# A change to a kernel

A Trainium2 kernel in Tile. Each change is traced through the code before it is run; then its result is given, and at the end why.

## The inputs

From the reference program:

~~~python
D_MODEL = 1024
BATCH = 1
SEQ = 256
DEPTH = 2
CTX_LEN = 256
GRID_W = 64
N_MIXERS = 4
Q_BLOCK = 128
ROPE_THETA = 10000.0
NORM_EPS = 1e-6
N_MOD = 9
D_FF = 2816
NEG_INF = -1e30
DA_QK_DIM = 64
DA_HEADS = D_MODEL // (2 * DA_QK_DIM)
DA_V_DIM = 2 * DA_QK_DIM
DA_QKV = 2 * DA_HEADS * 2 * DA_QK_DIM + DA_HEADS * DA_V_DIM
GA_HEAD_DIM = 128
GA_HEADS = D_MODEL // GA_HEAD_DIM
GA_KV_HEADS = 2
MLA_HEADS = 16
MLA_Q_RANK = 256
MLA_KV_RANK = 128
MLA_NOPE_DIM = 64
MLA_ROPE_DIM = 32
MLA_V_DIM = 64
SWA_HEAD_DIM = 64
SWA_HEADS = D_MODEL // SWA_HEAD_DIM
SWA_KV_HEADS = 2
WINDOW = 128
BAND = Q_BLOCK + 2 * WINDOW
DEPTH_2 = 1
HEAD_DIM = 64
DSA_GROUPS = ((128, 1), (512, 4), (2048, 16))
DSA_HEADS_PER_GROUP = 4
DSA_HEADS = DSA_HEADS_PER_GROUP * len(DSA_GROUPS)
MOBA_HEADS = 8
MOBA_BLOCK = 256
MOBA_TOPK = 3
MOBA_Q_CHUNK = 64
D_FF_2 = ((8 * D_MODEL // 3 + 127) // 128) * 128
DSA_WIDTH = DSA_HEADS * HEAD_DIM
MOBA_WIDTH = MOBA_HEADS * HEAD_DIM
EPS = 1e-6
NEG = -1e30
def setup_inputs(seed=0):
    out = dict(first_inputs(seed))
    for name, value in second_inputs(seed + 1).items():
        if name != "x":
            out[name + "_2"] = value
    return out
def setup_inputs(seed=0):
    import zlib
    import numpy as np
    out = dict(_drawn_inputs(seed))
    spreads = {}
    factors = {'da_subln': 4.321,
     'ga_q_norm': 8.0,
     'ga_k_norm': 8.0,
     'norm_ffn1_2': 8.0,
     'norm_mix_2': 8.0,
     'norm_ffn2_2': 23.447,
     'norm_final_2': 8.123}
    for name, (base, spread) in spreads.items():
        noise = np.random.default_rng([zlib.crc32(name.encode()), seed]).standard_normal(out[name].shape)
        drawn = base * np.exp(spread * noise) if base else spread * noise
        out[name] = __import__('jax').numpy.asarray(drawn.astype(out[name].dtype))
    for name, factor in factors.items():
        out[name] = (out[name] * factor).astype(out[name].dtype)
    return out
~~~

## The kernel

This version passes the check below. Parts that the changes do not touch are left out, as marked.

~~~python
from contextlib import ExitStack
import concourse.bass as bass
import concourse.tile as tile
from concourse import mybir
from concourse._compat import with_exitstack
F32 = mybir.dt.float32
F32R = mybir.dt.float32r
AF = mybir.ActivationFunctionType
ALU = mybir.AluOpType
AX = mybir.AxisListType
P = 128
D = 1024
KB = D // P
S = 256
DFF = 2816
NJ = DFF // P
EPS = 1e-6
GA_SCALE = 128.0 ** -0.5
N_RAW = 5
N_WS = 8
N_SCR = 6
N_ARENA = 34
class Split:
    def __init__(self, pool, tag, name, nblk, width):
        self.width = width
        self.kpu = 1024 // width
        n = -(-nblk // self.kpu)
        self.hi = [pool.tile([P, self.kpu, width], F32R, tag=tag, name=f"{name}_h{i}") for i in range(n)]
        self.lo = [pool.tile([P, self.kpu, width], F32R, tag=tag, name=f"{name}_l{i}") for i in range(n)]
    def at(self, which, k, c0=0, c1=None):
        u = (self.hi if which == 0 else self.lo)[k // self.kpu]
        return u[:, k % self.kpu, c0:(self.width if c1 is None else c1)]
class Rec:
    pass
class Order:
    def __init__(self):
        self.todo = []
    def add(self, due, fn):
        self.todo.append((due, len(self.todo), fn))
    def steps(self, due, steps):
        for dt, fn in steps:
            self.add(due + dt, fn)
    def issue(self):
        for _, _, fn in sorted(self.todo, key=lambda x: x[:2]):
            fn()
class Kern:
    def __init__(self, ctx, tc, a):
# ... lines 48 to 50 left out
        ep = lambda **kw: ctx.enter_context(tc.tile_pool(**kw))
# ... lines 52 to 60 left out
    def nm(self, s):
        self.n += 1
        return f"{s}{self.n}"
    def ps(self):
        return self.psp.tile([P, 512], F32, tag="ps", name=self.nm("ps"))
    def unit(self, shape, dt=F32):
        return self.ar.tile(shape, dt, tag="u", name=self.nm("u"))
    def scr(self, shape):
        return self.scrp.tile(shape, F32, tag="scr", name=self.nm("scr"))
    def small(self, n):
        return self.sm.tile([P, n], F32, tag=f"sm{n}", name=self.nm("sm"))
    def asplit(self, nblk, width):
        return Split(self.ar, "u", self.nm("s"), nblk, width)
    def split(self, hi, lo, src):
        self.nc.scalar.activation(hi, src, AF.Copy)
        self.nc.vector.tensor_tensor(lo, src, hi.bitcast(F32), ALU.subtract)
    def split_scaled(self, hi, lo, src, scale):
        self.nc.scalar.activation(hi, src, AF.Copy, scale=scale)
        self.nc.vector.scalar_tensor_tensor(lo, src, scale, hi.bitcast(F32), ALU.mult, ALU.subtract)
    def mm3(self, out, lhi, llo, rhi, rlo, start, stop):
        mm = self.nc.tensor.matmul
        mm(out, lhi, rhi, start=start, stop=False)
        mm(out, lhi, rlo, start=False, stop=False)
        mm(out, llo, rhi, start=False, stop=stop)
    def wdma(self, src, shape):
        raw = self.rawp.tile(shape, F32, tag="raw", name=self.nm("raw"))
        self.nc.sync.dma_start(raw, src)
        return raw
    def wsplit(self, raw, arena=False):
        shape = raw.shape
        if arena:
            hi, lo = self.unit(shape, F32R), self.unit(shape, F32R)
        else:
            hi = self.wsp.tile(shape, F32R, tag="ws", name=self.nm("wh"))
            lo = self.wsp.tile(shape, F32R, tag="ws", name=self.nm("wl"))
        self.split(hi, lo, raw)
        return hi, lo
    def wload(self, src, shape, arena=False):
        return self.wsplit(self.wdma(src, shape), arena)
    def wdma256(self, w, c0):
        return [
            self.wdma(w[512 * x:512 * x + 512, c0:c0 + 256].rearrange("(k p) c -> p k c", p=P), [P, 4, 256])
            for x in range(2)
        ]
    def wcols(self, w, c0, nk=KB):
        return self.wload(w[:, c0:c0 + P].rearrange("(k p) c -> p k c", p=P), [P, nk, P])
    def wrows(self, w, k, arena=False):
        return self.wload(w[k * P:(k + 1) * P, :], [P, D], arena)
    def wpair(self, w, kp, c0, n=512):
        return self.wload(
            w[kp * 256:(kp + 1) * 256, c0:c0 + n].rearrange("(k p) c -> p k c", p=P), [P, 2, n]
        )
    def setup(self):
        nc, a, cp = self.nc, self.a, self.cp
        self.ident = cp.tile([P, P], F32, name="ident")
        nc.sync.dma_start(self.ident, a["k_ident"])
        self.junk = cp.tile([P, 512], mybir.dt.bfloat16, name="junk")
        self.mhalf = cp.tile([P, 1], F32, name="mhalf")
        nc.vector.memset(self.mhalf, -0.5)
        cc = cp.tile([16, P], F32, name="cc")
        nc.sync.dma_start(cc[0:8, :], a["c"].rearrange("b (k p) -> (b k) p", p=P))
        nc.sync.dma_start(cc[8:16, :], a["c_ctx"].rearrange("(k p) -> k p", p=P))
        pt = self.ps()
        nc.tensor.transpose(pt[:, 0:16], cc, self.ident[0:16, 0:16])
        self.sc = cp.tile([P, KB, 32], F32, name="sc")
        nc.vector.memset(self.sc, 0.0)
        nc.scalar.activation(
            self.sc[:, :, 0:2], pt[:, 0:16].rearrange("p (s k) -> p k s", s=2), AF.Silu
        )
        self.adab = [self.cols(a["ada_b"][0].rearrange("(k p) -> k p", p=P), 72, "adab0")]
        self.ng = self.cols(a["norm_g"].rearrange("l n (k p) -> (l n k) p", p=P), 96, "ng")
        self.mods = [cp.tile([P, 72, 2], F32, name=f"mods{i}") for i in range(2)]
        self.amod = [cp.tile([P, 3, 2, KB], F32, name=f"amod{i}") for i in range(2)]
        self.gmod = [cp.tile([P, 3, 2, KB], F32, name=f"gmod{i}") for i in range(2)]
        self.sel = cp.tile([P, 2, 2], F32, name="sel")
        iv = self.ident.rearrange("p (h q r) -> p h q r", h=2, q=2)
        nc.vector.tensor_tensor(self.sel, iv[:, 0, :, 0:2], iv[:, 1, :, 0:2], ALU.add)
    def setup_late(self):
        nc, a, cp = self.nc, self.a, self.cp
        self.adab.append(self.cols(a["ada_b"][1].rearrange("(k p) -> k p", p=P), 72, "adab1"))
        n2 = cp.tile([24, P], F32, name="n2")
        for i, nme in enumerate(("norm_ffn1_2", "norm_mix_2", "norm_ffn2_2")):
            nc.scalar.dma_start(n2[8 * i:8 * i + 8, :], a[nme].rearrange("b (k p) -> (b k) p", p=P))
        self.n2 = self.cols(None, 24, "n2c", rows=n2)
    def cols(self, src, n, name, rows=None):
        nc = self.nc
        if rows is None:
            rows = self.scr([n, P])
            nc.scalar.dma_start(rows, src)
        pt = self.ps()
        nc.tensor.transpose(pt[:, 0:n], rows, self.ident[0:n, 0:n])
        t = self.cp.tile([P, n], F32, name=name)
        nc.vector.tensor_copy(t, pt[:, 0:n])
        return t
    def ada_group(self, i, gi):
        nc = self.nc
        w = self.a["ada_w"][i]
        ng = 4 if gi < 4 else 2
        pm = self.ps()
        for k in range(KB):
            for h in range(ng // 2):
                raw = self.rawp.tile([P, D], F32, tag="raw", name=self.nm("ada"))
# ... lines 163 to 192 left out
    def fill(self, n=1):
        while n and self.pending:
            if next(self.pending[0], self) is self:
                self.pending.pop(0)
            else:
                n -= 1
    def mod_a(self, i, j):
        for s in range(2):
            m = 3 * j + 1
            self.nc.vector.scalar_tensor_tensor(
                self.amod[i][:, j, s, :], self.mods[i][:, m * 8:m * 8 + 8, s], 1.0,
                self.ng[:, (6 * i + 2 * j) * 8:(6 * i + 2 * j) * 8 + 8], ALU.add, ALU.mult,
            )
    def mod_g(self, i, j):
        for s in range(2):
            m = 3 * j + 2
            self.nc.vector.scalar_tensor_tensor(
                self.gmod[i][:, j, s, :], self.mods[i][:, m * 8:m * 8 + 8, s],
                1.0 if j == 1 else 0.5,
                self.ng[:, (6 * i + 2 * j + 1) * 8:(6 * i + 2 * j + 1) * 8 + 8], ALU.mult, ALU.mult,
            )
    def bcast_rows(self, col):
        nc = self.nc
        g = self.unit([P, D])
        for h in range(2):
            pt = self.ps()
            for b in range(4):
                k = 4 * h + b
                nc.tensor.transpose(
                    pt[:, b * P:(b + 1) * P], col[:, k:k + 1].to_broadcast([P, P]), self.ident
                )
            nc.scalar.activation(g[:, h * 512:(h + 1) * 512], pt, AF.Copy)
        return g
    def half_squares(self, src, ss):
        self.nc.scalar.activation(self.junk, src, AF.Square, scale=1.0 / 32, accum_out=ss)
    def rstd(self, ss):
        nc = self.nc
        v, r = self.small(1), self.small(1)
        nc.vector.scalar_tensor_tensor(v, ss[:, 0:1], EPS, ss[:, 1:2], ALU.add, ALU.add)
        nc.gpsimd.tensor_tensor(r, v, self.mhalf, ALU.pow)
        return r
    def rstd_of(self, ss, n, width):
        nc = self.nc
        v = self.small(width)
        nc.vector.tensor_scalar(v, ss, 1.0 / n, EPS, ALU.mult, ALU.add)
        r = self.small(width)
        nc.gpsimd.tensor_tensor(r, v, self.mhalf[:, 0:1].to_broadcast([P, width]), ALU.pow)
        return r
    def gated(self, h, y, g, half):
        nc = self.nc
        st = Rec()
        st.yg = []
        def products(k):
            if k == 0:
                st.ss = self.small(2)
            t = self.scr([P, 512])
            nc.vector.tensor_tensor(t, y[k], g[:, k * 512:(k + 1) * 512], ALU.mult)
            self.half_squares(y[k], st.ss[:, k:k + 1])
            st.yg.append(t)
        def stat():
            st.r = self.rstd(st.ss)
        def add():
            for k in range(2):
                sl = slice(k * 512, (k + 1) * 512)
                nc.vector.scalar_tensor_tensor(h[:, sl], st.yg[k], st.r, h[:, sl], ALU.mult, ALU.add)
        return [(-half, lambda: products(0)), (0.0, lambda: products(1)), (1.6, stat), (2.6, add)], 3.9, 0.6
    def plain(self, h, y, half, w=0.5):
        def add(k):
            sl = slice(k * 512, (k + 1) * 512)
            self.nc.vector.scalar_tensor_tensor(h[:, sl], y[k], w, h[:, sl], ALU.mult, ALU.add)
        return [(-half, lambda: add(0)), (0.0, lambda: add(1))], 0.8, half
    def begin(self, lT, nk, nt, w, tail):
        c = Rec()
        c.lT, c.nk, c.nt, c.w, c.tail = lT, nk, nt, w, tail
        c.y = [None] * nt
        c.ws = {}
        c.done = set()
        return c
    def load_rows(self, c, ks, arena=False):
        for kk in ks:
            c.ws[kk] = self.wrows(c.w, kk, arena)
    def piece(self, c, t, ks, halves=(0, 1)):
        if c.y[t] is None:
            c.y[t] = [self.ps(), self.ps()]
        for hf in halves:
            sl = slice(hf * 512, (hf + 1) * 512)
            for k in ks:
                hi, lo = c.ws[k]
                self.mm3(c.y[t][hf], c.lT.at(0, k, t * P, (t + 1) * P), c.lT.at(1, k, t * P, (t + 1) * P),
                         hi[:, sl], lo[:, sl], k == 0, k == c.nk - 1)
                c.done.add((t, k))
    def contract(self, c, residual, nxt):
        nk, nt, tail = c.nk, c.nt, c.tail
        for k0 in range(0, nk - tail, 2):
            if k0 not in c.ws:
                self.load_rows(c, (k0, k0 + 1))
            for t in range(nt):
                if (t, k0) not in c.done:
                    self.piece(c, t, (k0, k0 + 1))
        ks = range(nk - tail, nk)
        self.load_rows(c, ks, arena=True)
        o = Order()
        step = 0.216 * 6 * tail
        for t in range(nt):
            for hf in range(2):
                o.add(step * (t + hf / 2), lambda t=t, hf=hf: self.piece(c, t, ks, (hf,)))
        done = []
        for t in range(nt):
            steps, took, half = residual(t, c.y[t], step / 2)
            o.steps(step * (t + 1) + 0.2, steps)
            done.append((step * (t + 1) + 0.2 + took, half))
        nxt.enter(o, done, step * nt)
        o.issue()
    def to_features(self, out_hi, out_lo, src, nb, scale=1.0):
        pt = self.ps().rearrange("p (b t) -> p b t", t=P)
        for b in range(nb):
            self.nc.tensor.transpose(pt[:, b, :], src[:, b * P:(b + 1) * P], self.ident)
        self.split_scaled(out_hi, out_lo, pt[:, 0:nb, :], scale)
    def transposed_probs(self, pT, p, t, nk):
        pt = self.ps().rearrange("p (b t) -> p b t", t=P)
        for b in range(nk):
            self.nc.tensor.transpose(pt[:, b, :], p[:, b * P:(b + 1) * P], self.ident)
        sl = slice(t * P, (t + 1) * P)
        self.split(pT[0][:, 0:nk, sl], pT[1][:, 0:nk, sl], pt[:, 0:nk, :])
    def pipeline(self, items, stages, lags):
        for step in range(len(items) + max(x for x in lags if x is not None)):
            for fn, lag in zip(stages, lags):
                if lag is None:
                    fn(step)
                elif 0 <= step - lag < len(items):
                    fn(items[step - lag])
class Phase:
    T = S
    def __init__(self, k):
        self.k = k
        self.nc = k.nc
        self.a = k.a
        self.nt = self.T // P
    def scale(self, s):
        raise NotImplementedError
    def bias(self, s):
        return None
    def stats(self, t, half=0.0):
        k, h = self.k, self.h[t]
        st = Rec()
        def squares(hf):
            if hf == 0:
                st.ss = k.small(2)
            k.half_squares(h[:, hf * 512:(hf + 1) * 512], st.ss[:, hf:hf + 1])
        def rstd():
            st.r = k.rstd(st.ss)
        def rows():
            self.xn[t] = k.unit([P, D])
            for hf in range(2):
                sl = slice(hf * 512, (hf + 1) * 512)
                self.nc.vector.tensor_scalar(self.xn[t][:, sl], h[:, sl], st.r, None, ALU.mult)
        return [(-half, lambda: squares(0)), (0.0, lambda: squares(1)), (1.0, rstd), (1.8, rows)], 2.8
    def turn(self, tiles, blocks):
        nc, k = self.nc, self.k
        w = P * len(tiles)
        s = tiles[0] // 2
        pt = k.ps()[:, 0:len(blocks) * w].rearrange("p (b t) -> p b t", t=w)
        for q, b in enumerate(blocks):
            for x, t in enumerate(tiles):
                nc.tensor.transpose(pt[:, q, x * P:(x + 1) * P], self.xn[t][:, b * P:(b + 1) * P], k.ident)
        A, B = self.scale(s), self.bias(s)
        c0 = tiles[0] * P
        for q, b in enumerate(blocks):
            hi, lo = self.xT.at(0, b, c0, c0 + w), self.xT.at(1, b, c0, c0 + w)
            if B is None:
                k.split_scaled(hi, lo, pt[:, q, :], A[:, b:b + 1])
            else:
                f = k.scr([P, w])
                nc.scalar.activation(f, pt[:, q, :], AF.Identity, scale=A[:, b:b + 1], bias=B[:, b:b + 1])
                nc.vector.tensor_copy(hi, f)
                nc.vector.tensor_tensor(lo, f, hi.bitcast(F32), ALU.subtract)
    def enter(self, o, done, t_end):
        self.xT = self.k.asplit(KB, self.T)
        self.xn = [None] * self.nt
        ready = []
        for t in range(self.nt):
            steps, took = self.stats(t, done[t][1])
            o.steps(done[t][0], steps)
            ready.append(done[t][0] + took)
        self.ready = ready
        if self.T == 512:
            for s in range(2):
                for kk in range(4):
                    o.add(ready[2 * s + 1] + 0.9 * kk,
                          lambda s=s, kk=kk: self.turn((2 * s, 2 * s + 1), (2 * kk, 2 * kk + 1)))
        else:
            for t in range(2):
                for kk in range(2):
                    o.add(ready[t] + 0.9 * kk, lambda t=t, kk=kk: self.turn((t,), range(4 * kk, 4 * kk + 4)))
        self.lead(o, t_end)
    def lead(self, o, t_end):
        pass
    def columns(self, p, w, t0, t1):
        hi, lo = w
        for b in range(KB):
            self.k.mm3(p[:, t0:t1], hi[:, b, :], lo[:, b, :],
                       self.xT.at(0, b, t0, t1), self.xT.at(1, b, t0, t1), b == 0, b == KB - 1)
    def tokens(self, pp, w, kp, tiles, n=512):
        hi, lo = w
        for t in tiles:
            for q in range(2):
                b = 2 * kp + q
                self.k.mm3(pp[t][:, 0:n], self.xT.at(0, b, t * P, (t + 1) * P), self.xT.at(1, b, t * P, (t + 1) * P),
                           hi[:, q, :], lo[:, q, :], b == 0, b == KB - 1)
class Modulated(Phase):
    def __init__(self, k, i, j):
        self.i, self.j = i, j
        super().__init__(k)
    def scale(self, s):
        return self.k.amod[self.i][:, self.j, s, :]
    def bias(self, s):
        m = 3 * self.j
        return self.k.mods[self.i][:, m * 8:m * 8 + 8, s]
    def gates(self):
        self.g = [self.k.bcast_rows(self.k.gmod[self.i][:, self.j, s, :]) for s in range(self.nout // 2)]
    def residual(self, t, y, half):
        return self.k.gated(self.h[t], y, self.g[t // 2], half)
class Ffn:
    def next_pair(self, q, jp):
        k = self.k
        w, c0 = (self.wg, self.wu)[q]
        self.w[q] = [k.wsplit(x) for x in k.wdma256(w, c0 + jp * 256)]
        self.p[q] = [k.ps(), k.ps()]
    def lead(self, o, t_end):
        if self.T == S:
            return self.lead_tokens(o, t_end)
        k = self.k
        self.begun = S
        self.w = [None, None]
        self.p = [[None, None] for _ in range(2)]
        def dma(q):
            if q == 0:
                self.raw = [None, None]
            w, c0 = (self.wg, self.wu)[q]
            self.raw[q] = k.wdma256(w, c0)
        def split(q):
            self.w[q] = [k.wsplit(x) for x in self.raw[q]]
            self.p[q] = [k.ps(), k.ps()]
        for q in range(2):
            o.add(t_end - 10 + q, lambda q=q: dma(q))
            o.add(t_end - 5 + 4 * q, lambda q=q: split(q))
            for c in range(2):
                o.add(t_end + 5.2 * q + 2.6 * c, lambda q=q, c=c: self.half(q, c, 0, S))
    def lead_tokens(self, o, t_end):
        k = self.k
        self.w, self.p = [None, None], [[None, None] for _ in range(2)]
        self.tw, raw, self.tok = {}, {}, {}
        parts = [(0, 0), (0, 1), (1, 0)]
        def dma(jp, q):
            w, c0 = (self.wg, self.wu)[q]
            raw[jp, q] = k.wdma256(w, c0 + jp * 256)
        def split(jp, q):
            self.tw[jp, q] = [k.wsplit(x, arena=jp > 0) for x in raw[jp, q]]
        for n, (jp, q) in enumerate(parts):
            o.add(t_end - 15 + 2.6 * n, lambda jp=jp, q=q: dma(jp, q))
            o.add(t_end - 14 + 2.6 * n, lambda jp=jp, q=q: split(jp, q))
            for t in range(2):
                at = (max(t_end, self.ready[0] + 1.9), self.ready[1] + 1.9)[t]
                o.add(at + 2.6 * n, lambda jp=jp, q=q, t=t: self.token_half(jp, q, t))
    def token_half(self, jp, q, t):
        if q == 0:
            self.tok[jp, t] = self.k.ps()
        p = self.tok[jp, t][:, 256 * q:256 * q + 256]
        for b in range(KB):
            hi, lo = self.tw[jp, q][b // 4]
            self.k.mm3(p, self.xT.at(0, b, t * P, (t + 1) * P), self.xT.at(1, b, t * P, (t + 1) * P),
                       hi[:, b % 4, :], lo[:, b % 4, :], b == 0, b == KB - 1)
    def token_post(self, jp, t):
        k, nc = self.k, self.nc
        p = self.tok[jp, t]
        sg, hf = k.scr([P, 256]), k.scr([P, 256])
        nc.scalar.activation(sg, p[:, 0:256], AF.Silu)
        nc.vector.tensor_tensor(hf, sg, p[:, 256:512], ALU.mult)
        def turn():
            u, b0, sl = 2 * jp // 4, 2 * jp % 4, slice(t * P, (t + 1) * P)
            k.to_features(self.hT.hi[u][:, b0:b0 + 2, sl], self.hT.lo[u][:, b0:b0 + 2, sl], hf, 2)
        return turn
    def half(self, q, c, t0, t1):
        p = self.p[q][c]
        for b in range(KB):
            hi, lo = self.w[q][b // 4]
            cc = slice(c * P, (c + 1) * P)
            self.k.mm3(p[:, t0:t1], hi[:, b % 4, cc], lo[:, b % 4, cc],
                       self.xT.at(0, b, t0, t1), self.xT.at(1, b, t0, t1), b == 0, b == KB - 1)
    def post(self, j, pg, pu):
        k, T = self.k, self.T
        sg = k.scr([P, T])
        self.nc.scalar.activation(sg, pg[:, 0:T], AF.Silu)
        hf = k.scr([P, T])
        self.nc.vector.tensor_tensor(hf, sg, pu[:, 0:T], ALU.mult)
        k.split(self.hT.at(0, j), self.hT.at(1, j), hf)
    def body(self, nxt):
        k, T = self.k, self.T
        self.hT = k.asplit(NJ, T)
        first = 0
        late = []
        if T == S:
            first = 2
            self.begun = 0
            (w, c0) = self.wu
            self.tw[1, 1] = [k.wsplit(x) for x in k.wdma256(w, c0 + 256)]
            self.next_pair(0, first)
            for t in range(2):
                late.append(self.token_post(0, t))
            self.token_half(1, 1, 0)
            late.pop(0)()
            self.token_half(1, 1, 1)
            late.pop(0)()
            self.next_pair(1, first)
            for t in range(2):
                late.append(self.token_post(1, t))
        for jp in range(first, NJ // 2):
            t0 = self.begun if jp == 0 else 0
            for q in range(2):
                p = self.p[q]
                for c in range(2):
                    if t0 < T:
                        self.half(q, c, t0, T)
                    if jp:
                        k.fill(self.fills)
                    if late:
                        late.pop(0)()
                    if q:
# ... lines 521 to 525 left out
        if self.gates:
            self.gates()
        k.contract(k.begin(self.hT, NJ, self.nt, self.wd, 4 if self.nt == 4 else 6), self.residual, nxt)
class ModFfn(Ffn, Modulated):
    fills = 0
    def __init__(self, k, i, j, T):
        self.T = T
        super().__init__(k, i, j)
        self.nout = self.nt
        w = self.a["ffn_w_in"][i, j // 2]
        self.wg, self.wu, self.wd = (w, 0), (w, DFF), self.a["ffn_w_out"][i, j // 2]
class FirstFfn(ModFfn):
    fills = 1
    def start(self):
# ... lines 540 to 546 left out
        for t in range(4):
            nc.sync.dma_start(self.h[t], (a["x"] if t < 2 else a["ctx"])[0, (t % 2) * P:(t % 2 + 1) * P, :])
        mod = []
        w = [None, None]
        def dma_mod(b):
            mod.append([
                k.wdma(a["ada_w"][0, :, q * D + b * P:q * D + (b + 1) * P].rearrange("(k p) c -> p k c", p=P),
                       [P, KB, P]) for q in range(2)])
        def dma_w(x):
            w[x] = [k.wdma(src[512 * x:512 * x + 512, c0:c0 + 256].rearrange("(k p) c -> p k c", p=P), [P, 4, 256])
                    for src, c0 in (self.wg, self.wu)]
        def split_w(x):
            for q in range(2):
                self.w[q][x] = k.wsplit(w[x][q])
        def mod_products(b):
            pm = k.ps()
            for kk in range(KB):
                for q in range(2):
                    g = 32 * (2 * (kk % 2) + q)
                    nc.tensor.matmul(pm[g:g + 32, 0:P], k.sc[:, kk, :], mod[b][q][:, kk, :],
                                     start=kk < 2, stop=kk >= KB - 2)
            ms = k.scr([P, P])
            nc.scalar.activation(ms, pm[:, 0:P], AF.Copy)
            return pm, ms
        def mod_columns(b, pm, ms):
            pc = pm[:, 256:260].rearrange("p (q s) -> p q s", q=2)
            nc.tensor.matmul(pc, ms, k.sel, start=True, stop=True)
            mv = k.mods[0].rearrange("p (m k) s -> p m k s", k=KB)[:, 0:2, b, :]
            bv = k.adab[0].rearrange("p (m k) -> p m k", k=KB)[:, 0:2, b:b + 1]
            nc.vector.tensor_tensor(mv, pc, bv.to_broadcast([P, 2, 2]), ALU.add)
            nc.vector.scalar_tensor_tensor(k.amod[0][:, 0, :, b], k.mods[0][:, KB + b, :], 1.0,
                                           k.ng[:, b:b + 1].to_broadcast([P, 2]), ALU.add, ALU.mult)
        def turn_in(b):
            pt = k.ps()
            for t in range(4):
                nc.tensor.transpose(pt[:, t * P:(t + 1) * P], self.xn[t][:, b * P:(b + 1) * P], k.ident)
            return pt
        def modulate(b, pt):
            f = k.scr([P, self.T])
            for s in range(2):
                sl = slice(s * S, (s + 1) * S)
                nc.scalar.activation(f[:, sl], pt[:, sl], AF.Identity,
                                     scale=self.scale(s)[:, b:b + 1], bias=self.bias(s)[:, b:b + 1])
            hi, lo = self.xT.at(0, b), self.xT.at(1, b)
            nc.vector.tensor_copy(hi, f)
            nc.vector.tensor_tensor(lo, f, hi.bitcast(F32), ALU.subtract)
        def products(b, q):
            for c in range(2):
                hi, lo = self.w[q][b // 4]
                cc = slice(c * P, (c + 1) * P)
                k.mm3(self.p[q][c], hi[:, b % 4, cc], lo[:, b % 4, cc], self.xT.at(0, b), self.xT.at(1, b),
                      b == 0, b == KB - 1)
        dma_mod(0)
        dma_w(0)
        for b in range(1, 4):
            dma_mod(b)
        o = Order()
        for t in range(4):
            steps, took = self.stats(t)
            o.steps(1.46 * t, steps)
        o.issue()
        pt = None
        for b in range(KB + 1):
            if b < KB:
                pm, ms = mod_products(b)
                nt = turn_in(b)
            if b == 0:
                split_w(0)
            if b:
                products(b - 1, 0)
            if b < KB:
                mod_columns(b, pm, ms)
                modulate(b, nt)
            if b == 2:
                dma_w(1)
            if b == 4:
                split_w(1)
            if 2 <= b < 6:
                dma_mod(b + 2)
            if b:
                products(b - 1, 1)
class PlainFfn(Ffn, Phase):
    fills = 0
    def __init__(self, k, n, wg, wu, wd):
        super().__init__(k)
        self.n = n
        self.wg, self.wu, self.wd = (wg, 0), (wu, 0), wd
    def scale(self, s):
        return self.k.n2[:, 8 * self.n:8 * self.n + 8]
    gates = None
    def residual(self, t, y, half):
        return self.k.plain(self.h[t], y, half)
class DiffAttention(Modulated):
    T = 512
    nout = 4
    def block(self, part, h, r):
        r.part, r.h = part, h
        r.w = self.k.wcols(self.w, part * 1024 + h * P)
        r.p = self.k.ps()
    def lead(self, o, t_end):
        self.w = self.a["da_w_in"][0]
        self.setup(o, t_end)
        self.started = []
        for n, (h, part) in enumerate(((0, 0), (0, 1), (1, 0), (1, 1))):
            r = Rec()
            self.started.append(r)
            o.add(t_end - 8 + 2.6 * n, lambda r=r, h=h, part=part: self.block(part, h, r))
            o.add(t_end + 2.6 * n, lambda r=r: self.columns(r.p, r.w, 0, S))
    def setup(self, o, t_end):
        nc, k, a = self.nc, self.k, self.a
        def consts():
            lam = k.scr([P, 256])
            nc.sync.dma_start(lam, a["da_lambda"].rearrange("b f d -> b (f d)").to_broadcast([P, 256]))
            pr = k.scr([P, 2, 64])
            lv = lam.rearrange("p (a b d) -> p a b d", a=2, b=2)
            nc.vector.tensor_tensor(pr, lv[:, :, 0, :], lv[:, :, 1, :], ALU.mult)
            ls, le = k.small(2), k.small(2)
            nc.vector.tensor_reduce(ls, pr, AX.X, ALU.add)
            nc.scalar.activation(le, ls, AF.Exp)
            self.nlam = k.cp.tile([P, 1], F32, name="nlam")
            nc.vector.tensor_tensor(self.nlam, le[:, 1:2], le[:, 0:1], ALU.subtract)
            lam_init = 0.8 - 0.6
            nc.vector.tensor_scalar(self.nlam, self.nlam, -lam_init, None, ALU.add)
            self.sub = k.cp.tile([P, 1], F32, name="subln")
            nc.sync.dma_start(self.sub, a["da_subln"].rearrange("b d -> d b"))
            nc.vector.tensor_scalar(self.sub, self.sub, 1.0 - lam_init, None, ALU.mult)
            self.onesc = k.cp.tile([P, 1], F32, name="onesc")
            nc.vector.memset(self.onesc, 1.0)
            self.rt = k.unit([P, 3, S])
            nc.sync.dma_start(self.rt, a["k_rope64"])
        self.consts = consts
    def rope_in(self, r):
        nc, k = self.nc, self.k
        r.dst = k.unit([P, 2, 512], F32R)
        r.x = k.scr([P, S])
        nc.scalar.activation(r.x, r.p[:, 0:S], AF.Copy)
        sc = 0.125 if r.part == 0 else 1.0
        k.split_scaled(r.dst[:, 0, S:512], r.dst[:, 1, S:512], r.p[:, S:512], sc)
    def rope_out(self, r):
        nc, k = self.nc, self.k
        nc.tensor.matmul(r.p[:, 0:S], self.rt[:, 2, 0:P], r.x, start=True, stop=True)
        f = k.scr([P, S])
        nc.vector.tensor_tensor(f, r.p[:, 0:S], self.rt[:, 1, :], ALU.mult)
        nc.vector.tensor_tensor(r.x, r.x, self.rt[:, 0, :], ALU.mult)
        nc.vector.tensor_tensor(f, f, r.x, ALU.add)
        sc = 0.125 if r.part == 0 else 1.0
        k.split_scaled(r.dst[:, 0, 0:S], r.dst[:, 1, 0:S], f, sc)
    def body(self, nxt):
        nc, k, a = self.nc, self.k, self.a
        h = self.h
        hd = k.dp.tile([4, P, D], F32, name="h_spill")
        for t in range(4):
            nc.sync.dma_start(hd[t], h[t])
        self.consts()
        blocks = [[None, None] for _ in range(8)]
        for r in self.started:
            self.columns(r.p, r.w, S, 512)
            self.rope_in(r)
            blocks[r.h][r.part] = r
        v = [[k.unit([P, 2, 512], F32R) for _ in range(4)] for _ in range(2)]
        for half in range(2):
            pp = [k.ps() for _ in range(4)]
            for kp in range(4):
                self.tokens(pp, k.wpair(self.w, kp, 2048 + half * 512), kp, range(4))
                if half == 0:
                    self.rope_out(self.started[kp])
            for t in range(4):
                k.split(v[0][2 * half + t // 2][:, t % 2, :], v[1][2 * half + t // 2][:, t % 2, :], pp[t])
        self.oT = k.asplit(8, 512)
        todo = []
        late = []
        for hh in range(2, 8):
            for part in range(2):
                r = Rec()
                blocks[hh][part] = r
                def first(r=r, hh=hh, part=part):
                    self.block(part, hh, r)
                    self.columns(r.p, r.w, 0, S)
                def second(r=r):
                    self.columns(r.p, r.w, S, 512)
                    self.rope_in(r)
                    late.append(lambda: self.rope_out(r))
                todo += [first, second]
        items = []
        for hh in range(8):
            for s in range(2):
                g = Rec()
                g.h, g.s = hh, s
                g.k0, g.nk = (0, 4) if s == 0 else (2, 2)
                for tt in range(2):
                    it = Rec()
                    it.g, it.tt = g, tt
                    items.append(it)
        def scores(it):
# ... lines 741 to 744 left out
            w = g.nk * P
            q, kk = [blocks[g.h][x].dst for x in range(2)]
            e = k.unit([P, 2, 512])
            nm, den, r = k.small(2), k.small(2), k.small(2)
            for sb in range(2):
                pr = slice(64 * sb, 64 * sb + 64)
                sc = k.ps()
                tq, tk = slice(t * P, (t + 1) * P), slice(g.k0 * P, 512)
                k.mm3(sc[:, 0:w], q[pr, 0, tq], q[pr, 1, tq], kk[pr, 0, tk], kk[pr, 1, tk], True, True)
                nc.vector.tensor_reduce(nm[:, sb:sb + 1], sc[:, 0:w], AX.X, ALU.max, negate=True)
                nc.scalar.activation(e[:, sb, 0:w], sc[:, 0:w], AF.Exp,
                                     bias=nm[:, sb:sb + 1], accum_out=den[:, sb:sb + 1])
# ... lines 757 to 762 left out
        def turn(it):
            g = it.g
            if it.tt == 0:
                g.pT = [k.unit([P, 4, S], F32R) for _ in range(2)]
            k.transposed_probs(g.pT, it.pm, it.tt, g.nk)
        def values(it):
            g = it.g
            if it.tt == 0:
                return
            g.po = k.ps()
            c = (g.h % 4) * P
            for b in range(g.nk):
                kb = g.k0 + b
                vh, vl = [x[2 * (g.h // 4) + kb // 2][:, kb % 2, c:c + P] for x in v]
                k.mm3(g.po[:, 0:S], vh, vl, g.pT[0][:, b, :], g.pT[1][:, b, :], b == 0, b == g.nk - 1)
            g.sq = k.scr([P, S])
            nc.scalar.activation(g.sq, g.po[:, 0:S], AF.Square)
# ... lines 780 to 782 left out
                return
            for tt in range(2):
                nc.tensor.matmul(g.po[:, S + tt:S + tt + 1], g.sq[:, tt * P:(tt + 1) * P], self.onesc,
                                 start=True, stop=True)
            v1 = k.small(2)
            nc.vector.tensor_tensor(v1, g.po[:, S:S + 2], g.r0, ALU.mult)
            nc.vector.tensor_tensor(v1, v1, g.r0, ALU.mult)
            rs = k.rstd_of(v1, P, 2)
            g.rs = k.small(2)
            nc.vector.tensor_tensor(g.rs, rs, g.r0, ALU.mult)
        def outs(it):
            g = it.g
            if it.tt == 0:
                return
            of = k.scr([P, S])
            nc.scalar.activation(of, g.po[:, 0:S], AF.Copy, scale=self.sub)
            for tt in range(2):
                nc.tensor.transpose(g.po[:, S + tt * P:S + (tt + 1) * P],
                                    g.rs[:, tt:tt + 1].to_broadcast([P, P]), k.ident)
            nc.vector.tensor_tensor(of, of, g.po[:, S:2 * S], ALU.mult)
            c = slice(g.s * S, (g.s + 1) * S)
            k.split(self.oT.at(0, g.h)[:, c], self.oT.at(1, g.h)[:, c], of)
        def between(step):
            if late:
                late.pop(0)()
            if todo:
                todo.pop(0)()
            k.fill(1 if step % 8 else 2)
            for fn in ahead.get(step, ()):
                fn()
        c = k.begin(self.oT, 8, 4, a["da_w_out"][0], 4)
        ahead = {
            24: [lambda: k.load_rows(c, (0, 1))],
            26: [lambda: k.load_rows(c, (2, 3))],
            28: [lambda: k.piece(c, 3, (0, 1))],
            30: [lambda: k.piece(c, 3, (2, 3))],
            32: [self.gates, lambda: k.piece(c, 2, (0, 1))],
            33: [lambda: k.piece(c, 2, (2, 3))],
            34: [lambda: k.piece(c, 1, (0, 1))],
            35: [lambda: k.piece(c, 1, (2, 3))],
        }
        k.pipeline(items, (scores, between, turn, values, square_sums, outs), (0, None, 1, 2, 3, 4))
        k.fill(99)
        for t in range(4):
            h[t] = k.unit([P, D])
            nc.sync.dma_start(h[t], hd[t])
        nxt.h = h
        k.contract(c, self.residual, nxt)
class GroupedAttention(Modulated):
    T = 512
    nout = 2
    def lead(self, o, t_end):
        k = self.k
        self.w = self.a["ga_w_in"][0]
        self.pq = [[None] * 2 for _ in range(2)]
        self.rope_tables(o, t_end)
        def piece(kp):
            if kp == 0:
                self.pq[0] = [k.ps() for _ in range(2)]
            self.tokens(self.pq[0], self.wq[kp], kp, range(2))
        self.wq = [None] * 4
        for kp in range(4):
            def load(kp=kp):
                self.wq[kp] = k.wpair(self.w, kp, 0)
            o.add(t_end - 8 + 2.6 * kp, load)
            o.add(t_end + 2.6 * kp, lambda kp=kp: piece(kp))
    def rope_tables(self, o, t_end):
        nc, k, a = self.nc, self.k, self.a
        def load():
            self.rt = k.unit([P, 2, 2, P])
            nc.sync.dma_start(self.rt, a["k_rope128"])
            self.gn = k.unit([P, 2, P])
            nc.sync.dma_start(self.gn[:, 0, :], a["ga_q_norm"].to_broadcast([P, P]))
            nc.sync.dma_start(self.gn[:, 1, :], a["ga_k_norm"].to_broadcast([P, P]))
        def fold():
            rt, gn = self.rt, self.gn
            self.tabs = tabs = k.unit([P, 2, 2, 2, P])
            sw = lambda x: x.rearrange("p (e two) -> p e two", two=2)
            for qk in range(2):
                for t in range(2):
                    nc.vector.tensor_tensor(tabs[:, qk, t, 0, :], rt[:, t, 0, :], gn[:, qk, :], ALU.mult)
                    for par in range(2):
                        nc.vector.tensor_tensor(
                            sw(tabs[:, qk, t, 1, :])[:, :, par], sw(rt[:, t, 1, :])[:, :, par],
                            sw(gn[:, qk, :])[:, :, 1 - par], ALU.mult)
        self.fold = fold
        o.add(t_end - 8, load)
    def rope(self, dst, src, tabs, nh):
        nc, k = self.nc, self.k
        cs, sn = tabs
        t1, t2 = k.scr([P, nh * P]), k.scr([P, nh * P])
        v = lambda x: x.rearrange("p (h d) -> p h d", d=P)
        nc.vector.tensor_tensor(v(t1), v(src), cs[:, None, :].to_broadcast([P, nh, P]), ALU.mult)
        sw = lambda x: x.rearrange("p (h e two) -> p h e two", two=2, e=P // 2)
        s4 = sn.rearrange("p (e two) -> p e two", two=2)
        for par in range(2):
            nc.vector.tensor_tensor(
                sw(t2)[:, :, :, par], sw(src)[:, :, :, 1 - par],
                s4[:, None, :, par].to_broadcast([P, nh, P // 2]), ALU.mult,
            )
        nc.vector.tensor_tensor(dst, t1, t2, ALU.add)
    def heads(self, p, t, qk, nh):
        nc, k = self.nc, self.k
        ss = k.small(4)
        for x in range(nh):
            nc.scalar.activation(k.junk[:, 0:P], p[:, x * P:(x + 1) * P], AF.Square, accum_out=ss[:, x:x + 1])
        r = k.rstd_of(ss[:, 0:nh], P, nh)
        xn = k.scr([P, nh * P])
        for x in range(nh):
            nc.scalar.activation(xn[:, x * P:(x + 1) * P], p[:, x * P:(x + 1) * P], AF.Copy, scale=r[:, x:x + 1])
        tok = k.scr([P, nh * P])
        if t < 2:
            self.rope(tok, xn, (self.tabs[:, qk, t, 0, :], self.tabs[:, qk, t, 1, :]), nh)
        else:
            nc.vector.tensor_tensor(tok.rearrange("p (h d) -> p h d", d=P), xn.rearrange("p (h d) -> p h d", d=P),
                                    self.gn[:, 1:2, :].to_broadcast([P, nh, P]), ALU.mult)
        return tok
    def body(self, nxt):
        nc, k, a = self.nc, self.k, self.a
        qT = k.asplit(8, S)
        kT = k.asplit(2, 512)
        v = [k.unit([P, 4, S], F32R) for _ in range(2)]
        def q_heads(c, t):
            tok = self.heads(self.pq[c][t], t, 0, 4)
            sl = slice(t * P, (t + 1) * P)
            return lambda: k.to_features(qT.hi[c][:, :, sl], qT.lo[c][:, :, sl], tok, 4, GA_SCALE)
        def k_heads(pp, t):
            tok = self.heads(pp[t], t, 1, 2)
            sl = slice(t * P, (t + 1) * P)
            return lambda: k.to_features(kT.hi[0][:, :, sl], kT.lo[0][:, :, sl], tok, 2)
        self.fold()
        pk = [k.ps() for _ in range(4)]
        todo = []
        for kp in range(4):
            self.tokens(pk, k.wpair(self.w, kp, 1024), kp, range(4))
            if kp < 2:
                todo.append(q_heads(0, kp))
            else:
                todo.pop(0)()
        self.pq[1] = [k.ps() for _ in range(2)]
        for kp in range(4):
            t = kp
            self.tokens(self.pq[1], k.wpair(self.w, kp, 512), kp, range(2))
            k.split(v[0][:, t, :], v[1][:, t, :], pk[t][:, 256:512])
            todo.append(k_heads(pk, t))
            if kp >= 1:
                todo.pop(0)()
        todo.pop(0)()
# ... lines 931 to 940 left out
        def scores(it):
            g, t = it.g, it.t
            sc = k.ps()
            k.mm3(sc, qT.at(0, g.x, t * P, (t + 1) * P), qT.at(1, g.x, t * P, (t + 1) * P),
                  kT.at(0, g.kv), kT.at(1, g.kv), True, True)
            nm, den, r = k.small(1), k.small(1), k.small(1)
            nc.vector.tensor_reduce(nm, sc, AX.X, ALU.max, negate=True)
            it.e = k.unit([P, 512])
            nc.scalar.activation(it.e, sc, AF.Exp, bias=nm, accum_out=den)
            nc.vector.reciprocal(r, den)
            if t == 0:
                nc.scalar.activation(it.e, it.e, AF.Copy, scale=r)
            else:
                nc.vector.tensor_scalar(it.e, it.e, r, None, ALU.mult)
        def between(step):
            if more and step >= 1:
                more.pop(0)()
        def turn(it):
            g = it.g
            if it.t == 0:
                g.pT = [k.unit([P, 4, S], F32R) for _ in range(2)]
            k.transposed_probs(g.pT, it.e, it.t, 4)
        def values(it):
            g = it.g
            if it.t == 0:
                return
            po = k.ps()
            for b in range(4):
                k.mm3(po[:, 0:S], v[0][:, b, g.kv * P:(g.kv + 1) * P], v[1][:, b, g.kv * P:(g.kv + 1) * P],
                      g.pT[0][:, b, :], g.pT[1][:, b, :], b == 0, b == 3)
            k.split(oT.at(0, g.x), oT.at(1, g.x), po[:, 0:S])
        k.pipeline(items, (scores, between, turn, values), (0, None, 2, 4))
        self.h = nxt.h = self.h[0:2]
        self.gates()
        k.contract(k.begin(oT, 8, 2, a["ga_w_out"][0], 6), self.residual, nxt)
class HybridMixer(Phase):
    def scale(self, s):
        return self.k.n2[:, 8:16]
    def residual(self, t, y, half):
        return self.k.plain(self.h[t], y, half, 0.5)
    def project(self, c0):
        p = self.k.ps()
        self.columns(p, self.k.wcols(self.w, c0), 0, S)
        return p[:, 0:S]
    def lead(self, o, t_end):
        self.w = self.a["w_in_2"][0]
        self.first = []
        def load():
            self.pats = [self.k.unit([P, 2, 2, S]) for _ in range(2)]
            for x in range(2):
                self.nc.sync.dma_start(self.pats[x], self.a["k_pats"][:, 2 * x:2 * x + 2])
            self.first.append(self.k.wcols(self.w, 2304))
        o.add(t_end - 6, load)
    def attend(self, jobs, every):
        nc, k = self.nc, self.k
        items = []
        for oT, ob, heads in jobs:
            j = Rec()
            j.dst = (oT.at(0, ob), oT.at(1, ob))
            for hi, grp in enumerate(heads):
                hd = Rec()
# ... lines 1002 to 1006 left out
        def scores(it):
# ... lines 1008 to 1010 left out
            for g, (qT, kT, pb, base, pat, slope, v) in enumerate(grp):
                pr = slice(base, base + 64)
                sc = k.ps()
                k.mm3(sc[:, 0:wd], qT.at(0, pb, t * P, (t + 1) * P)[pr, :], qT.at(1, pb, t * P, (t + 1) * P)[pr, :],
                      kT.at(0, pb, 0, wd)[pr, :], kT.at(1, pb, 0, wd)[pr, :], True, True)
                nc.vector.scalar_tensor_tensor(e[:, g, 0:wd], self.pats[pat // 2][:, pat % 2, t, 0:wd], slope,
                                               sc[:, 0:wd], ALU.mult, ALU.add)
            nm, den, r = k.small(1), k.small(1), k.small(1)
            ev = e[:, :, 0:wd]
            nc.vector.tensor_reduce(nm, ev, AX.XY, ALU.max, negate=True)
            nc.scalar.activation(ev, ev, AF.Exp, bias=nm, accum_out=den)
            nc.vector.reciprocal(r, den)
            nc.vector.tensor_scalar(ev, ev, r, None, ALU.mult)
        def turn(it):
            hd, t = it.hd, it.t
            nk = t + 1
            if t == 0:
                hd.pT = [k.unit([P, 2, 2, S], F32R) for _ in hd.grp]
            for g in range(len(hd.grp)):
                pt = k.ps().rearrange("p (b t) -> p b t", t=P)
                for b in range(nk):
                    nc.tensor.transpose(pt[:, b, :], it.e[:, g, b * P:(b + 1) * P], k.ident)
                sl = slice(t * P, (t + 1) * P)
                k.split(hd.pT[g][:, 0, 0:nk, sl], hd.pT[g][:, 1, 0:nk, sl], pt[:, 0:nk, :])
# ... lines 1035 to 1050 left out
    def body(self, nxt):
        nc, k, a, h = self.nc, self.k, self.a, self.h
        w = self.w
        hd = k.dp.tile([2, P, D], F32, name="h_spill2")
# ... lines 1055 to 1062 left out
        def values(c0, n, dst, head0):
            pp = [k.ps(), k.ps()]
            for kp in range(4):
                self.tokens(pp, k.wpair(w, kp, c0, n), kp, range(2), n)
            for t in range(2):
                for x in range(n // 256):
# ... lines 1069 to 1075 left out
        def vt(dst, n):
            return [[z[n // 4][:, (n % 4) * 2 + b, :] for b in range(2)] for z in dst]
        def qk(dst, x, c0, scale, w0=None):
            if w0:
                p = k.ps()
                self.columns(p, w0, 0, S)
                p = p[:, 0:S]
            else:
                p = self.project(c0 + x * P)
            k.split_scaled(dst.at(0, x), dst.at(1, x), p, scale)
        for x in range(4):
            qk(qb, x, 2304, 0.125, self.first[0] if x == 0 else None)
            qk(kb, x, 2816, 1.0)
        values(3328, 512, vb, 0)
        todo = []
        def every(n=1):
            for _ in range(n):
                if todo:
                    todo.pop(0)()
# ... lines 1095 to 1106 left out
        def up(wsrc, nk, y, x):
            hi, lo = k.wcols(wsrc, x * P, nk)
            p = k.ps()
            for b in range(nk):
                k.mm3(p[:, 0:S], hi[:, b, :], lo[:, b, :], y.at(0, b), y.at(1, b), b == 0, b == nk - 1)
            return p[:, 0:S]
        def gate(c0, x, dst):
            nc.scalar.activation(dst, self.project(c0 + x * P), AF.Tanh, scale=0.5)
        def gated_b(x):
            th = k.scr([P, S])
            gate(4864, x, th)
            nc.vector.scalar_tensor_tensor(fb[x // 4][:, x % 4, :], th, 1.0, up(a["w_up_b_2"][0], 4, yb, x),
                                           ALU.add, ALU.mult)
# ... lines 1120 to 1125 left out
        for x in range(2):
# ... lines 1127 to 1133 left out
            jobs.append((ya, x, heads))
        self.attend(jobs, lambda step: every(2 if step < 3 else 1))
        every(99)
        mT = k.asplit(8, S)
        for x in range(8):
# ... lines 1139 to 1141 left out
            nc.vector.tensor_tensor(f, f, fb[x // 4][:, x % 4, :], ALU.add)
            k.split(mT.at(0, x), mT.at(1, x), f)
        for t in range(2):
            h[t] = k.unit([P, D])
# ... lines 1146 to 1148 left out
class Final(Phase):
    def enter(self, o, done, t_end):
        nc, k, a = self.nc, self.k, self.a
        def load():
            self.g = k.unit([P, D])
            nc.sync.dma_start(self.g, a["norm_final_2"].rearrange("(b d) -> b d", b=1).to_broadcast([P, D]))
        o.add(t_end - 8, load)
        for t in range(2):
            st = Rec()
            def squares(hf, t=t, st=st):
                if hf == 0:
                    st.ss = k.small(2)
                k.half_squares(self.h[t][:, hf * 512:(hf + 1) * 512], st.ss[:, hf:hf + 1])
            def store(t=t, st=st):
                r = k.rstd(st.ss)
                x = k.unit([P, D])
                for hf in range(2):
                    sl = slice(hf * 512, (hf + 1) * 512)
                    nc.vector.scalar_tensor_tensor(x[:, sl], self.h[t][:, sl], r, self.g[:, sl], ALU.mult, ALU.mult)
                    nc.sync.dma_start(a["out"][0, t * P:(t + 1) * P, sl], x[:, sl])
            end, half = done[t]
            o.steps(end, [(-half, lambda sq=squares: sq(0)), (0.0, lambda sq=squares: sq(1)), (0.8, store)])
    def body(self, nxt):
        pass
def run(k):
# ... lines 1174 to 1187 left out
    for n, ph in enumerate(phases):
# ... lines 1189 to 1191 left out
        if n == 2:
            k.pending.append(k.ada_group(1, 4))
            ph.fills = 1
        ph.body(phases[n + 1] if n + 1 < len(phases) else None)
@with_exitstack
def tile_hybrid_stack(ctx: ExitStack, tc: tile.TileContext, a: dict):
    run(Kern(ctx, tc, a))
def constants():
    import numpy as np
    f4 = np.float32
    def rope(rot, by_features=False):
        rows = S // 64
        row = np.repeat(np.arange(rows), 64).astype(f4)
        col = np.tile(np.arange(64), rows).astype(f4)
# ... lines 1206 to 1211 left out
        if by_features:
            swap = np.zeros((P, S), f4)
            swap[np.arange(P), np.arange(P) ^ 1] = 1.0
            return np.ascontiguousarray(
                np.stack([np.tile(cs.T, (2, 1)), np.tile(sn.T, (2, 1)), swap], axis=1))
# ... lines 1217 to 1230 left out
_INS = [
# ... lines 1232 to 1238 left out
def kernel(**inputs):
# ... lines 1240 to 1245 left out
    data = {name: _np.ascontiguousarray(inputs[name]) for name in _INS}
    data.update(constants())
    arrays, aps = {}, {}
    for name, arr in data.items():
        arrays[f"in_{name}_dram"] = arr
        aps[name] = nc.dram_tensor(
            f"in_{name}_dram", arr.shape, _mybir.dt.from_np(arr.dtype), kind="ExternalInput"
        ).ap()
    aps["out"] = nc.dram_tensor("out_0_dram", (1, S, D), _mybir.dt.float32, kind="ExternalOutput").ap()
# ... lines 1255 to 1259 left out
~~~

## The check

Each version is built for the chip and then run in the instruction-level simulator with its race detector on. The run must end, and the outputs must be finite and agree with the reference within bounds. A version can fail by a data race, a semaphore race, a deadlock, NaN or inf, wrong values, a read of memory that it has not written, or a refusal by the build. The simulator fills memory that was never written with NaN and refuses most reads of bytes that still belong to an earlier tile. Tile gives a tile its slot at its first write; tiles of one tag take their slots in the order in which the code first writes them, while other ready work may be reordered; a deadlock over slots is found when the kernel is built.

## Change 1, to the kernel above

~~~diff
--- before.py
+++ after.py
@@ -374,11 +374,12 @@
             steps, took = self.stats(t, done[t][1])
             o.steps(done[t][0], steps)
             ready.append(done[t][0] + took)
+        self.go = max(t_end, ready[self.nt // 2 - 1] + (4.2 if self.T == 512 else 1.9))
         self.ready = ready
         if self.T == 512:
             for s in range(2):
                 for kk in range(4):
-                    o.add(ready[2 * s + 1] + 0.9 * kk,
+                    o.add(ready[2 * s + 1] + 1.4 * (1 - s) + 0.9 * kk,
                           lambda s=s, kk=kk: self.turn((2 * s, 2 * s + 1), (2 * kk, 2 * kk + 1)))
         else:
             for t in range(2):
@@ -437,7 +438,7 @@
             o.add(t_end - 10 + q, lambda q=q: dma(q))
             o.add(t_end - 5 + 4 * q, lambda q=q: split(q))
             for c in range(2):
-                o.add(t_end + 5.2 * q + 2.6 * c, lambda q=q, c=c: self.half(q, c, 0, S))
+                o.add(self.go + 5.2 * q + 2.6 * c, lambda q=q, c=c: self.half(q, c, 0, S))
     def lead_tokens(self, o, t_end):
         k = self.k
         self.w, self.p = [None, None], [[None, None] for _ in range(2)]
@@ -452,7 +453,7 @@
             o.add(t_end - 15 + 2.6 * n, lambda jp=jp, q=q: dma(jp, q))
             o.add(t_end - 14 + 2.6 * n, lambda jp=jp, q=q: split(jp, q))
             for t in range(2):
-                at = (max(t_end, self.ready[0] + 1.9), self.ready[1] + 1.9)[t]
+                at = (self.go, self.ready[1] + 1.9)[t]
                 o.add(at + 2.6 * n, lambda jp=jp, q=q, t=t: self.token_half(jp, q, t))
     def token_half(self, jp, q, t):
         if q == 0:
@@ -651,7 +652,7 @@
             r = Rec()
             self.started.append(r)
             o.add(t_end - 8 + 2.6 * n, lambda r=r, h=h, part=part: self.block(part, h, r))
-            o.add(t_end + 2.6 * n, lambda r=r: self.columns(r.p, r.w, 0, S))
+            o.add(self.go + 2.6 * n, lambda r=r: self.columns(r.p, r.w, 0, S))
     def setup(self, o, t_end):
         nc, k, a = self.nc, self.k, self.a
         def consts():
@@ -845,7 +846,7 @@
             def load(kp=kp):
                 self.wq[kp] = k.wpair(self.w, kp, 0)
             o.add(t_end - 8 + 2.6 * kp, load)
-            o.add(t_end + 2.6 * kp, lambda kp=kp: piece(kp))
+            o.add(self.go + 2.6 * kp, lambda kp=kp: piece(kp))
     def rope_tables(self, o, t_end):
         nc, k, a = self.nc, self.k, self.a
         def load():
~~~

### Trace

1. The diff in order.
 - `enter`: adds `self.go`, a plain number.
 - `enter`, T == 512: the `turn` calls for s=0 are due 1.4 later. They touch one `ps` bank, `scr` tiles, reads of `xn[0..1]`, and writes of `xT` columns 0:256.
 - `Ffn.lead`: the four `half(q, c, 0, S)` calls move from `t_end` to `self.go` (`p[q][c]` banks, `ws` tiles).
 - `lead_tokens`: the inline max becomes `self.go`.
 - `DiffAttention.lead`: `columns(r.p, r.w, 0, S)` moves to `self.go`.
 - `GroupedAttention.lead`: `piece(kp)` moves to `self.go`.
 - No shape, tag, pool or instruction is added. Only the order of emission in `Order.issue` moves.

2. Is `self.go` set before it is read? It is assigned after the loop that fills `ready` and before `self.lead(o, t_end)`. `o.add(self.go + ...)` evaluates it at that point. `Final.enter` overrides `enter` and never reads it. The printed part of `FirstFfn.start` calls `stats` directly and no `lead`. The index `ready[self.nt // 2 - 1]` is `ready[1]` for nt=4 and `ready[0]` for nt=2. Closed.

3. T == 256: `go = max(t_end, ready[0] + 1.9)`, exactly the expression removed from `lead_tokens`. The turns in the `else` branch are untouched, so these phases keep their order. The phase list is left out of the print. The DiffAttention and T=512 FFN contracts have nt=4 and tail 4, and T=512 consumers take `h[0..3]`.

4. The numbers for T == 512: step = 0.216*6*4 = 5.184, `t_end` = 20.736. `gated` gives took 3.9, so done[1] = 10.368+0.2+3.9 = 14.468 and ready[1] = 17.268.
 - Old s=0 turns: 17.268, 18.168, 19.068, 19.968; consumers from 20.736.
 - New turns: 18.668, 19.568, 20.468, 21.368; go = max(20.736, 21.468) = 21.468.
 The last producer is emitted 0.1 before the first consumer.

5. Could a consumer be emitted before its `xT` block is written? `half` and `columns` read all eight blocks of columns 0:256, and the last pair comes at 21.368 < 21.468. `piece(0)` for tokens reads blocks 0 and 1 of tiles 0 and 1, written at 18.668. The s=1 half is read only in bodies (`half(..., t0, T)` with `begun = S`, `columns(..., S, 512)`, `tokens(..., range(4))`), after `o.issue()`. `xn[1]` rows are at 16.268, before 18.668. Closed by those dues.

6. Arena order: do the `xT` first writes now fall behind another "u" tile? `xn[2]` is first written at 15.552+0.2+3.9+1.8 = 21.452. The last turn is at 21.368, so all eight `xT` units still precede it, and `xn[0]`, `xn[1]` have their last readers before it. The grouped `load` is at 12.736, unchanged. The first consumer (21.468) now follows `xn[2]` rows, but it frees no arena tile that `xn[2]` could need. First-write order in the arena is the same as before.

7. `scr`, N_SCR = 6: each turn with a bias writes two `f` tiles. `yg` of t=3 is written at 18.344 and 20.936 and released by `add` at 23.536. Between 18.344 and 23.536 there are now eight `f` tiles. Does one wait for the slot of `yg3[0]`, with `add` behind it on VectorE? That needs fixed rotation. With slots taken from the free pool, live tiles are at most two `yg` plus two `f`; `yg` of t=2 ended at 18.352. In a rotation the old order, with yg2[0], yg2[1], four `f`, then `yg3[0]` at 18.344 before add(2) at 18.352, would already put a seventh tile on six slots. Four live tiles fit in six.

8. PSUM: `y[2]` is last read at 15.752, `y[3][0]` at 18.344, `y[3][1]` at 20.936. At 20.468 the live banks are `y[3][1]` and the turn's bank. From 21.468 consumers hold at most four banks (`p[q][c]` or `r.p`; two for `pq[0]`), plus a turn bank at 27.636 to 30.336. The pool size is not printed, but this demand is not above the old one: consumers start later.

9. `has_written`: each consumer owns its bank, and its first group (columns 0:S) ends before the second opens in the body. The Trainium skill's PSUM page says a starting matmul clears bits over the whole 2 KiB bank. Turns interleaved at 27.636 onward write another tile's bank, so no open sum loses its bits.

10. `ws` and `raw`: four blocks (or two FFN splits) take 2*4 = 8 `ws` tiles, loaded at unchanged dues. All are read again in the body, so their lifetime ends where it did. FFN raws are four of five. Later consumers block no load inside the order.

11. The s=1 turns: the fourth consumer is at 29.268, after the turn at 28.536. That turn writes columns 256:512 while consumers read 0:256. The bytes are disjoint, and Tile orders any tile-level conflict by emission. `small` tiles are not allocated in any moved call.

12. Weighing: no fault found. The riskiest access is the first `half`/`columns` read of `xT` at 21.468, closed by the last turn at 21.368; next is the arena order, closed by 21.368 < 21.452. The forecast is a pass with the same arithmetic in a shifted order.

Verdict before the run: it passes the check (chance of passing: 95 in 100).

### Result

The version passed the check.

## Why change 1 passed

A near version read memory that it had not written, or went out of bounds:

~~~text
RuntimeError: Attempt to read data for sbuf tensor s447_h3_2862 (id: 415) accessed memory that's potentially conflicting with
  - s94_h5_598 (line 28, id: 103)
~~~

From that version to this one:

~~~diff
--- before.py
+++ after.py
@@ -375,4 +375,5 @@
             o.steps(done[t][0], steps)
             ready.append(done[t][0] + took)
+        self.go = max(t_end, ready[self.nt // 2 - 1] + (4.2 if self.T == 512 else 1.9))
         self.ready = ready
         if self.T == 512:
@@ -438,5 +439,5 @@
             o.add(t_end - 5 + 4 * q, lambda q=q: split(q))
             for c in range(2):
-                o.add(t_end + 5.2 * q + 2.6 * c, lambda q=q, c=c: self.half(q, c, 0, S))
+                o.add(self.go + 5.2 * q + 2.6 * c, lambda q=q, c=c: self.half(q, c, 0, S))
     def lead_tokens(self, o, t_end):
         k = self.k
@@ -453,5 +454,5 @@
             o.add(t_end - 14 + 2.6 * n, lambda jp=jp, q=q: split(jp, q))
             for t in range(2):
-                at = (max(t_end, self.ready[0] + 1.9), self.ready[1] + 1.9)[t]
+                at = (self.go, self.ready[1] + 1.9)[t]
                 o.add(at + 2.6 * n, lambda jp=jp, q=q, t=t: self.token_half(jp, q, t))
     def token_half(self, jp, q, t):
@@ -652,5 +653,5 @@
             self.started.append(r)
             o.add(t_end - 8 + 2.6 * n, lambda r=r, h=h, part=part: self.block(part, h, r))
-            o.add(t_end + 2.6 * n, lambda r=r: self.columns(r.p, r.w, 0, S))
+            o.add(self.go + 2.6 * n, lambda r=r: self.columns(r.p, r.w, 0, S))
     def setup(self, o, t_end):
         nc, k, a = self.nc, self.k, self.a
@@ -846,5 +847,5 @@
                 self.wq[kp] = k.wpair(self.w, kp, 0)
             o.add(t_end - 8 + 2.6 * kp, load)
-            o.add(t_end + 2.6 * kp, lambda kp=kp: piece(kp))
+            o.add(self.go + 2.6 * kp, lambda kp=kp: piece(kp))
     def rope_tables(self, o, t_end):
         nc, k, a = self.nc, self.k, self.a
~~~

`Order.issue` sorts calls by due, so a read due before its write is emitted first. The reader tests this for the first `half` or `columns` over columns 0:S: it reads all eight blocks of `xT`.

With `gated`, `ready[1]` is 17.268, so the turns with `1.4 * (1 - s)` are due at 18.668, 19.568, 20.468 and 21.368. `self.go` is max(20.736, 17.268 + 4.2) = 21.468, and all four turns precede the reader by at least 0.1.

The near version had the same late turns but kept `t_end + 5.2 * q + 2.6 * c` and `t_end + 2.6 * n`. Its first reader, at 20.736, came before the turn for blocks 6 and 7 at 21.368. A `Split` of width 512 puts two blocks in a unit, so those blocks are `h3`, the unit in the message, `s447_h3_2862`. The bytes still counted as those of `s94_h5_598`. Whether `half` or `columns` was the reader is not printed. `piece(0)` reads blocks 0 and 1 only, and the change to `lead_tokens` has the same value.

The kernel before the change was protected by turns ending at 19.968, before 20.736. The rule comes from the code's sort together with the message. A simulator pass does not test timing on a chip.

The trace in hindsight. The forecast was right. Steps 4 and 5 decided it, and their dues recount correctly.

Step 7, "at most two `yg` plus two `f`": three `yg` are live from 18.344 to 18.352, with no `f`; the peak is still four of six.
Step 9, "its first group (columns 0:S)": `piece` accumulates one group over 0:512 in each `pq[0]` bank.
Step 10, "All are read again in the body": the tiles of each `wq[kp]` are last read by `piece(kp)`, now 0.732 later; no `ws` load follows inside the order.

Step 7's free pool was a guess about the builder, and step 8 lacked the pool size. The result settles that slots and banks suffice in this build.

To carry over. When producers and consumers are placed by numeric dues and the producers are delayed, recompute the last producer's due against the first consumer that reads every block. A consumer that reads only the first blocks, like `piece(0)`, can stay safe while another breaks.
